# A change to a kernel

A Trainium2 kernel in raw Bass. Each change is traced through the code before it is run; then its result is given, and at the end why.

## The inputs

From the reference program:

~~~python
D_MODEL = 1024
BATCH = 1
SEQ = 512
DEPTH = 1
GLA_HEADS = 4
GLA_DK = 128
GLA_DV = 128
GLA_RANK = 16
GLA_TAU = 16.0
GLA_CHUNK = 64
CONV_CH = D_MODEL // 2
CONV_K = 3
SWA_Q_HEADS = 8
SWA_KV_HEADS = 2
SWA_HEAD_DIM = 64
SWA_WINDOW = 128
D_FF = 2816
FFN_CONV_K = 3
N_BRANCH = 3
EPS = 1e-6
MIX_SIZES = (
    GLA_HEADS * GLA_DK,
    GLA_HEADS * GLA_DK,
    GLA_HEADS * GLA_DV,
    GLA_HEADS * GLA_DV,
    GLA_RANK,
    CONV_CH,
    CONV_CH,
    CONV_CH,
    SWA_Q_HEADS * SWA_HEAD_DIM,
    SWA_KV_HEADS * SWA_HEAD_DIM,
    SWA_KV_HEADS * SWA_HEAD_DIM,
    N_BRANCH * D_MODEL,
)
D_IN_TOTAL = sum(MIX_SIZES)
DEPTH_2 = 2
ATTN_HEADS = 8
ATTN_HEAD_DIM = 64
ATTN_WIDTH = ATTN_HEADS * ATTN_HEAD_DIM
IDX_HEADS = 4
IDX_HEAD_DIM = 64
MAX_TOPK = 256
Q_BLOCK = 128
HGRN_HEADS = 4
HGRN_KEY_DIM = 128
HGRN_VAL_DIM = 128
HGRN_F_WIDTH = HGRN_HEADS * HGRN_KEY_DIM
HGRN_WIDTH = HGRN_HEADS * HGRN_VAL_DIM
HGRN_CHUNK = 64
D_FF_2 = -(-8 * D_MODEL // (3 * 256)) * 256
def setup_inputs(seed=0):
    out = dict(first_inputs(seed))
    for name, value in second_inputs(seed + 1).items():
        if name != "x":
            out[name + "_2"] = value
    return out
def setup_inputs(seed=0):
    import zlib
    import numpy as np
    out = dict(_drawn_inputs(seed))
    spreads = {}
    factors = {'gla_b_alpha': 8.0,
     'gla_norm_g': 7.172,
     'swa_sinks': 8.0,
     'g_ffn': 3.686,
     'norm_mix_2': 5.458,
     'norm_ffn_2': 4.767,
     'q_norm_2': 8.0,
     'k_norm_2': 8.0,
     'hgrn_norm_2': 8.0,
     'hgrn_lower_bound_2': 6.152}
    for name, (base, spread) in spreads.items():
        noise = np.random.default_rng([zlib.crc32(name.encode()), seed]).standard_normal(out[name].shape)
        drawn = base * np.exp(spread * noise) if base else spread * noise
        out[name] = __import__('jax').numpy.asarray(drawn.astype(out[name].dtype))
    for name, factor in factors.items():
        out[name] = (out[name] * factor).astype(out[name].dtype)
    return out
~~~

## The kernel

This version passes the check below. Parts that the changes do not touch are left out, as marked.

~~~python
from contextlib import ExitStack
import concourse.bass as bass
from concourse import mybir
import numpy as np
F32 = mybir.dt.float32
F32R = mybir.dt.float32r
I32 = mybir.dt.int32
U8 = mybir.dt.uint8
ALU = mybir.AluOpType
ACT = mybir.ActivationFunctionType
AX = mybir.AxisListType.X
P = 128
# ... lines 13 to 31 left out
TOPK = 128
# ... lines 33 to 146 left out
        self.y_out = sem("y_out")
        self.out_stored = sem("out_stored")
        self.act_chain = sem("act_chain")
        self.dve_chain = sem("dve_chain")
class Place:
    def __init__(self):
        self.p = self.q = self.hi = self.merged = 0
        self.fresh = 0
        self.bare = 0
        self.hold = None
def weight_panels(a):
    out = []
    def cols(w, c0, rows=None):
        r0, nk = rows or (0, w.shape[0] // P)
        v = w[r0 * P:(r0 + nk) * P, :].rearrange("(k p) n -> p k n", p=P)
        width = 256 if nk > 4 or rows else 512
        out.append((v[:, :, c0:c0 + width], nk, width))
    def merge(w, gates, wy, between=None):
        for j in range(2):
            cols(w, gates + 512 * j)
            if j == 0 and between:
                cols(w, between)
            cols(w, gates + 512 * j + 256)
            cols(wy, 512 * j)
    def ffn(w_up, w_down):
        for step, third in FFN_STEPS:
            i0 = sum(THIRDS[:third])
            if step == "up":
                for i in range(i0, i0 + THIRDS[third]):
                    cols(w_up, 256 * i)
                    cols(w_up, D_FF + 256 * i)
            else:
                for m in range(DC // 2):
                    cols(w_down, 256 * m, (2 * i0, 2 * THIRDS[third]))
    w = a["w_in"][0]
    for c in (C_GK, C_GK + 256, C_GA, C_GQ, C_GQ + 256, C_GV, C_GV + 256):
        cols(w, c)
    for j in range(2):
        for c in (C_CX, C_CC, C_CB):
            cols(w, c + 256 * j)
    for c in (C_SQ, C_SQ + 256, C_SK, C_GR):
        cols(w, c)
    for b, wy, between in ((1, "w_conv_o", C_GR + 256), (0, "w_gla_o", None), (2, "w_swa_o", None)):
        merge(w, C_GATE + b * D, a[wy][0], between)
    for m in range(4):
        cols(a["w_o"][0], 256 * m)
    ffn(a["w_up"][0], a["w_down"][0])
    for l in range(LAYERS):
        w = a["w_in_2"][l]
        for c in (C_HF, C_HQ, C_HF + 256, C_HQ + 256, C_HI, C_HI + 256,
                  C_IK, C_IQ, C_AQ, C_AQ + 256, C_AK, C_AK + 256, C_AV, C_AV + 256, C_HG, C_HG + 256):
            cols(w, c)
        merge(w, C_G2 + D, a["w_proj_hgrn_2"][l])
        merge(w, C_G2, a["w_proj_attn_2"][l])
        for m in range(4):
            cols(a["w_out_2"][l], 256 * m)
        ffn(a["w_ffn_in_2"][l], a["w_ffn_out_2"][l])
    return out
FFN_STEPS = (("up", 0), ("up", 1), ("down", 0), ("up", 2), ("down", 1), ("down", 2))
CORE_UNITS = NT * H // 2
SIDE_CORE_1 = 2 * 3 * 4 + 2 * 4 + 4 + 1
SIDE_CORE_2 = 2 + 5 + 4 * 5 + 1 + 5 + 4 + 4
MERGE_STEPS = 2 * (4 + 4 + 4)
SIDE_POST_1 = (4, 8)
# ... lines 211 to 220 stand in the diff
SLOPES = [2.0 ** -(h + 1) for h in range(AH)]
LOW_PIECE = 512
BARE_MIX_1, BARE_CONV, BARE_MIX_2, BARE_FFN = 2, 4, 4, 2
SHADOW = {(2, False): (2, 6), (4, False): (2, 2, 2, 2), (4, True): (0, 1, 2, 2, 3)}
def core_steps(total, unit, slot):
    second = 2 if total >= 5 * CORE_UNITS else 1
    return (1, second, share(total - (3 + second) * CORE_UNITS, CORE_UNITS, unit), 1, 1)[slot]
def share(total, parts, i):
    return total * (i + 1) // parts - total * i // parts
def build_program(nc, a, out):
    panels = weight_panels(a)
    n_panels = len(panels)
    ctx = ExitStack()
    with ctx:
        def sb(name, shape, dt=F32):
            return ctx.enter_context(nc.sbuf_tensor(name, shape, dt))
        xT = sb("xT", [P, DC, T])
        uh = sb("uh", [P, DC, T], F32R)
        ul_at = (nc.sbuf_base + 31) // 32 * 32
        ul = sb("ul", [P, DC, T], F32R)
        ring = (nc.sbuf_base + 31) // 32 * 32
        raw = [sb(f"raw{i}", [P, 2048]) for i in range(3)]
        wh = [sb(f"wh{i}", [P, 2048], F32R) for i in range(3)]
        tmp = [sb(f"tmp{i}", [P, 2, T]) for i in range(4)]
        const = sb("const", [P, N_CONST])
        summask = sb("summask", [P, N_SUM * P], F32R)
        pairmask = sb("pairmask", [P, LEVELS + 1, P], U8)
        ones = sb("ones", [P, P])
        vec = sb("vec", [P, N_VEC])
        vech = sb("vech", [P, N_VEC])
        top8 = sb("top8", [P, 8])
        stat = sb("stat", [P, 16])
        fconv = sb("fconv", [P, 3, 2 * FC])
        small = sb("small", [P, 64])
        cosT = sb("cosT", [P, T])
        sinT = sb("sinT", [P, T])
        walpha_at = (nc.sbuf_base + 31) // 32 * 32
        walpha = sb("walpha", [RANK, MIX])
        sinks = sb("sinks", [P, AH])
        iw = sb("iw", [P, NT, 4])
        ident, blk, rot = const[:, K_ID:K_ID + P], const[:, K_BLK:K_BLK + P], const[:, K_ROT:K_ROT + P]
        causal = const[:, K_CAUS:K_CAUS + P]
        dist = const[:, K_DIST:K_DIST + 2 * P]
        psum = ctx.enter_context(nc.psum_tensor("psum", [P, 8, T], F32))
        pair = [psum[:, 0:2, :], psum[:, 2:4, :]]
        X = [psum[:, 4 + b, :] for b in range(4)]
        X4 = psum[:, 4:8, :]
        arena = (nc.sbuf_base + 31) // 32 * 32
        def at(name, kib, shape, dt=F32):
            return nc.alloc_sbuf_tensor_at(name, shape, dt, offset=arena + int(kib * 1024))
        wl = [nc.alloc_sbuf_tensor_at(f"wl{i}", [P, 2048], F32R, offset=ring + 8192 * i) for i in range(3)]
        brh = [at(f"brh{b}", k, [P, MC, T], F32R) for b, k in enumerate((0, 63, 16))]
        brl = [at(f"brl{b}", k + 8, [P, MC, T], F32R) for b, k in enumerate((0, 63, 16))]
        gk = at("gk", 0, [P, H, T])
        lg = at("lg", 8, [P, H, T])
        gq = at("gq", 16, [P, H, T])
        gv = at("gv", 24, [P, NT, MIX])
        dec = at("dec", 32, [P, 2, N_SUM, P])
        cdec = at("cdec", 32, [P, 2, 5, P])
        chunkmask = at("chunkmask", 37, [P, P], U8)
        csum = at("csum", 38, [P, 4 * P], F32R)
        lth = at("lth", 41, [P, 2, 2, P], F32R)
        ltl = at("ltl", 43, [P, 2, 2, P], F32R)
        attT = at("attT", 45, [P, 2, P])
# ... lines 285 to 326 left out
        scale = at("scale", 67, [P, T])
# ... lines 328 to 335 left out
        assert arena + 79 * 1024 <= nc.sbuf_usable_end, (arena, nc.sbuf_usable_end)
# ... lines 337 to 349 left out
        def take_on(side, steps):
            for _ in range(steps):
                next(side)
# ... lines 353 to 369 left out
        def _(pe):
# ... lines 371 to 382 left out
            def ended():
                return sum(1 for end in panel_end if end)
# ... lines 385 to 470 left out
            def core(side, total, logs=0):
# ... lines 472 to 484 left out
                for u in range(CORE_UNITS):
                    m, hp = u // 2, u % 2
                    tok = slice(m * P, (m + 1) * P)
                    if u == 0:
                        take_on(side, core_steps(total, u, 0))
# ... lines 490 to 492 left out
                    for i in range(2):
                        if i > 0:
                            if u > 0:
                                take_on(side, core_steps(total, u, 0))
# ... lines 497 to 506 left out
                    take_on(side, core_steps(total, u, 1))
# ... lines 508 to 524 left out
                    take_on(side, core_steps(total, u, 2))
                    take_on(side, core_steps(total, u, 3))
# ... lines 527 to 540 left out
                    take_on(side, core_steps(total, u, 4))
# ... lines 542 to 544 left out
            def core_chunked(side, total):
# ... lines 546 to 553 left out
                for u in range(CORE_UNITS):
                    m, hp = u // 2, u % 2
                    if u == 0:
                        take_on(side, core_steps(total, u, 0))
# ... lines 558 to 568 left out
                    take_on(side, (core_steps(total, u, 0) if u > 0 else 0) + core_steps(total, u, 1))
# ... lines 570 to 582 left out
                    take_on(side, core_steps(total, u, 2) + core_steps(total, u, 3))
# ... lines 584 to 597 left out
                    take_on(side, core_steps(total, u, 4))
# ... lines 599 to 720 left out
            def side_core_2():
                yield from project(uh, ul, (0,))
                yield from project(uh, ul)
                queries = n.q - 1
                dst = new_pair()
                mm(dst[:, 0, :], rot, ik[:], start=True, stop=True)
                for m in range(NT):
                    ins = nc.tensor.transpose(dst[:, 1, 4 * m:4 * m + 4], iwT[:, m * P:(m + 1) * P], ident[HD:HD + 4, HD:HD + 4])
                ins.then_inc(S.pair_full, 1)
                pe.wait_ge(pair_free[queries % 2], queries // 2 + 1)
                turn(iq, rot)
                yield
                for j in range(4):
                    yield from project(uh, ul)
                    mine = n.q - 1
                    dst = new_pair()
                    pe.wait_ge(S.squared, t.up(S.squared))
                    for i in range(2):
                        ins = mm(dst[:, i, :], blk, qksq[:, i, :], start=True, stop=True)
                    ins.then_inc(S.pair_full, 1)
                    pe.wait_ge(pair_free[mine % 2], mine // 2 + 1)
                    turn(qk_pair[j], rot_gain[j // 2])
                    yield
                    if j == 0:
                        index(1)
                        yield
                yield from project_tokens()
                index(2)
                yield
                yield from project_tokens()
                yield from project(uh, ul)
# ... lines 752 to 794 left out
            for l in range(LAYERS):
# ... lines 796 to 803 left out
                core(side_core_2(), SIDE_CORE_2, 2 * l)
# ... lines 805 to 840 left out
        def _(act):
# ... lines 842 to 870 left out
            def wait_steps(k):
                for _ in range(k):
                    yield
# ... lines 874 to 955 left out
            def core(scale, side, total):
                def copy_logs(u):
                    act.wait_ge(S.lg_T, t.up(S.lg_T))
                    fn(lth[:, u % 2, :, :], X[0][:, 0:2 * P].rearrange("p (h f) -> p h f", h=2), ACT.Copy,
                       scale=scale).then_inc(S.lt_hi, 1)
                copy_logs(0)
                for u in range(CORE_UNITS):
                    n.hold = t.up(S.lev_ready, LEVELS)
                    for i in range(2):
                        if i > 0:
                            take_on(side, core_steps(total, u, 0))
                        act.wait_ge(S.sums_done, t.up(S.sums_done))
                        fn(dec[:, i, :, :].rearrange("p (b l) t -> p b (l t)", b=3), X4[:, 1:4, 0:3 * P],
                           ACT.Exp).then_inc(S.dec_done, 1)
                    if u + 1 < CORE_UNITS:
                        copy_logs(u + 1)
                    take_on(side, core_steps(total, u, 1))
                    act.wait_ge(S.kd_T, t.up(S.kd_T))
                    nc.scalar.copy(kdt[:], X[0][:, 0:2 * P].rearrange("p (h f) -> p h f", h=2)).then_inc(S.kdt_done, 1)
                    n.hold = None
                    take_on(side, core_steps(total, u, 2) + core_steps(total, u, 3))
                    if u + 1 < CORE_UNITS:
                        n.hold = t.at["lev_ready"] + LEVELS
                    take_on(side, core_steps(total, u, 4))
                finish(side)
            def core_chunked(scale, side, total):
# ... lines 982 to 986 left out
                for u in range(CORE_UNITS):
# ... lines 988 to 994 left out
                    take_on(side, core_steps(total, u, 0) + core_steps(total, u, 1))
# ... lines 996 to 998 left out
                    take_on(side, core_steps(total, u, 2) + core_steps(total, u, 3))
                    if u + 1 < CORE_UNITS:
                        n.hold = t.at["lev_ready"] + 2
                    take_on(side, core_steps(total, u, 4))
# ... lines 1003 to 1127 left out
            def ffn(conv, opened, g=None, final=None):
                for step, third in FFN_STEPS:
                    i0 = sum(THIRDS[:third])
# ... lines 1131 to 1186 left out
            def side_core_2():
# ... lines 1188 to 1255 left out
            assert len(loads) == N_LOADS
# ... lines 1257 to 1293 left out
            for l in range(LAYERS):
# ... lines 1295 to 1338 left out
                core(1.0, side_core_2(), SIDE_CORE_2)
# ... lines 1340 to 1359 left out
        def _(dve):
# ... lines 1361 to 1366 left out
            def wait_steps(k):
                for _ in range(k):
                    yield
            def passed(steps):
                yield from wait_steps(steps - 1)
                next_pair()
                yield
            def low(dst, src, high, sem=S.dve_chain):
                v.tensor_tensor(dst, src, high.bitcast(F32), ALU.subtract).then_inc(sem, 1)
                dve.wait_ge(sem, t.up(sem))
            def gather(s, final=False, first=False):
                dve.wait_ge(S.n_square, t.up(S.n_square))
                for b in range(2 if final else 1):
                    a = tmp[(s + 2) % 4] if first else tmp[s % 2 + 2 * b]
                    signal = S.dve_chain if final and b == 0 else S.n_part
                    if s == 0:
                        v.tensor_tensor(sqsum[:, b, :], a[:, 0, :], a[:, 1, :], ALU.add).then_inc(signal, 1)
                    else:
                        v.tensor_tensor(sqsum[:, b, :], sqsum[:, b, :], a[:, 0, :], ALU.add).then_inc(S.dve_chain, 1)
                        dve.wait_ge(S.dve_chain, t.up(S.dve_chain))
                        v.tensor_tensor(sqsum[:, b, :], sqsum[:, b, :], a[:, 1, :], ALU.add).then_inc(signal, 1)
                    dve.wait_ge(signal, t.up(signal))
                if s == DC // 2 - 2:
                    t.up(S.n_square, 2)
            def bare_low(s, g, dst=vl):
                for c in (2 * s, 2 * s + 1):
                    dve.wait_ge(S.v_hi, t.up(S.v_hi))
                    v.scalar_tensor_tensor(dst[:, c, :], xT[:, c, :], g(c), vh[:, c, :].bitcast(F32),
                                           ALU.mult, ALU.subtract).then_inc(S.v_lo, 1)
            def full(clipped=None):
                dve.wait_ge(S.pair_full, n.q)
                if n.bare:
                    n.bare -= 1
                    src = pair[(n.q - 1) % 2]
                    signal = S.pair_scaled if clipped is None else S.dve_chain
                    v.tensor_tensor(src, src, scale[:].unsqueeze(1).to_broadcast([P, 2, T]), ALU.mult).then_inc(signal, 1)
                    dve.wait_ge(signal, t.up(signal))
                    if clipped is not None:
                        v.tensor_scalar(clipped, src, 0.0, None, ALU.min).then_inc(S.pair_scaled, 1)
                        dve.wait_ge(S.pair_scaled, t.up(S.pair_scaled))
            def roots(g, bare, final=False, turns=None):
                dve.wait_ge(S.n_root, t.up(S.n_root))
                first = scale1 if final else scale
                v.reciprocal(first[:], root[:]).then_inc(S.dve_chain, 1)
                dve.wait_ge(S.dve_chain, t.up(S.dve_chain))
                if final:
                    v.tensor_tensor(scale[:], X[1], scale1[:], ALU.mult).then_inc(S.dve_chain, 1)
                    dve.wait_ge(S.dve_chain, t.up(S.dve_chain))
                    v.tensor_tensor(scale[:], scale[:], scale1[:], ALU.mult).then_inc(S.n_ratio, 1)
                    dve.wait_ge(S.n_ratio, t.up(S.n_ratio))
                    dve.wait_ge(S.n_root, t.up(S.n_root))
                    v.reciprocal(root[:], root[:]).then_inc(S.dve_chain, 1)
                    dve.wait_ge(S.dve_chain, t.up(S.dve_chain))
                    v.tensor_tensor(scale[:], root[:], scale1[:], ALU.mult).then_inc(S.scale_done, 1)
                    dve.wait_ge(S.scale_done, t.up(S.scale_done))
                n.bare = bare
                return shadow(g, turns or SHADOW[bare, final])
            def shadow(g, turns):
                def scaled(c):
                    v.scalar_tensor_tensor(normed[:, c % 2, :], xT[:, c, :], g(c), scale[:],
                                           ALU.mult, ALU.mult).then_inc(S.n_normed, 1)
                    dve.wait_ge(S.n_normed, t.up(S.n_normed))
                c = 0
                scaled(0)
                for turn in turns:
                    for _ in range(turn):
                        if c + 1 < DC:
                            scaled(c + 1)
                        dve.wait_ge(S.n_hi, t.up(S.n_hi))
# ... lines 1436 to 1442 stand in the diff
                def low_logs(u):
                    dve.wait_ge(S.lt_hi, t.up(S.lt_hi))
                    v.scalar_tensor_tensor(ltl[:, u % 2, :, :], X[0][:, 0:2 * P].rearrange("p (h f) -> p h f", h=2), scale,
                                           lth[:, u % 2, :, :].bitcast(F32), ALU.mult, ALU.subtract).then_inc(S.lt_lo, 1)
                low_logs(0)
                for u in range(CORE_UNITS):
# ... lines 1449 to 1454 stand in the diff
                    if u + 1 < CORE_UNITS:
                        low_logs(u + 1)
                    v.tensor_tensor(dec[:, :, LEVELS + 1, :], dec[:, :, LEVELS + 1, :], gk[:, heads, tok],
                                    ALU.mult).then_inc(S.kd_ready, 1)
                    v.tensor_tensor(dec[:, :, LEVELS, :], dec[:, :, LEVELS, :], gq[:, heads, tok], ALU.mult)
                    for l in range(LEVELS):
                        w = P >> (l + 1)
                        form = lambda x: x.rearrange("p h (g two w) -> p h g two w", two=2, w=w)
                        e, q, k = form(dec[:, :, l, :]), form(gq[:, heads, tok]), form(gk[:, heads, tok])
                        for part, x in ((1, q), (0, k)):
                            ins = v.tensor_tensor(e[:, :, :, part, :], e[:, :, :, part, :], x[:, :, :, part, :], ALU.mult)
                        ins.then_inc(S.lev_ready, 1)
                    take_on(side, core_steps(total, u, 1))
                    dve.wait_ge(S.att_done, t.up(S.att_done))
                    v.copy_predicated(attT[:], pairmask[:, LEVELS, :].unsqueeze(1).to_broadcast([P, 2, P]),
                                      X[1][:, 0:2 * P].rearrange("p (h t) -> p h t", h=2)).then_inc(S.dve_chain, 1)
                    dve.wait_ge(S.dve_chain, t.up(S.dve_chain))
                    for l in range(LEVELS):
                        if l - 1 in LEVEL_ENDS:
                            dve.wait_ge(S.att_done, t.up(S.att_done))
                        w = P >> (l + 1)
                        mask = odd_blocks(pairmask[:, l, :], l).unsqueeze(1).to_broadcast([P, 2, P // (2 * w), w])
                        dst = attT[:].rearrange("p h (g two w) -> p h g two w", two=2, w=w)[:, :, :, 1, :]
                        signal = S.pairs_done if l == LEVELS - 1 else S.dve_chain
                        v.copy_predicated(dst, mask, level_scores(l)).then_inc(signal, 1)
                        dve.wait_ge(signal, t.up(signal))
                    take_on(side, core_steps(total, u, 2))
                    take_on(side, core_steps(total, u, 3))
                    dve.wait_ge(S.out_done, t.up(S.out_done))
                    v.tensor_copy(gq[:, heads, tok], X[0][:, 0:2 * P].rearrange("p (h t) -> p h t", h=2)).then_inc(S.out_read, 1)
                    dve.wait_ge(S.kv_done, t.up(S.kv_done))
                    kv = X[1][:, 0:2 * P].rearrange("p (h f) -> p h f", h=2)
                    if m == 0:
                        v.tensor_copy(state[:, heads, :], kv).then_inc(S.state_done, 1)
                    else:
                        for i in range(2):
                            h = 2 * hp + i
                            ins = v.scalar_tensor_tensor(state[:, h, :], state[:, h, :], decay[:, i:i + 1], kv[:, i, :],
                                                         ALU.mult, ALU.add)
                        ins.then_inc(S.state_done, 1)
                    dve.wait_ge(S.state_done, t.up(S.state_done))
                    take_on(side, core_steps(total, u, 4))
                finish(side)
            def core_chunked(scale, side, total):
                v.memset(attT[:], 0.0).then_inc(S.dve_chain, 1)
                dve.wait_ge(S.dve_chain, t.up(S.dve_chain))
                decay = small[:, 20:22]
                def low_logs(u):
                    dve.wait_ge(S.lt_hi, t.up(S.lt_hi))
                    v.scalar_tensor_tensor(ltl[:, u % 2, :, :], X[0][:, 0:2 * P].rearrange("p (h f) -> p h f", h=2), scale,
                                           lth[:, u % 2, :, :].bitcast(F32), ALU.mult, ALU.subtract).then_inc(S.lt_lo, 1)
                low_logs(0)
                for u in range(CORE_UNITS):
                    m, hp = u // 2, u % 2
                    tok, heads = slice(m * P, (m + 1) * P), slice(2 * hp, 2 * hp + 2)
                    take_on(side, core_steps(total, u, 0))
                    dve.wait_ge(S.dec_done, t.up(S.dec_done))
                    v.tensor_copy(decay, cdec[:, :, C_CUM, P - 1]).then_inc(S.dve_chain, 1)
                    dve.wait_ge(S.dve_chain, t.up(S.dve_chain))
                    if u + 1 < CORE_UNITS:
                        low_logs(u + 1)
                    def scaled(slot, x):
                        return v.tensor_tensor(cdec[:, :, slot, :], cdec[:, :, slot, :], x[:, heads, tok], ALU.mult)
                    scaled(C_REST, gk).then_inc(S.kd_ready, 1)
                    half = lambda x, part: x[:, :, part * (P // 2):(part + 1) * (P // 2)]
# ... lines 1520 to 1525 left out
                    take_on(side, core_steps(total, u, 1))
# ... lines 1527 to 1532 left out
                    take_on(side, core_steps(total, u, 2) + core_steps(total, u, 3))
# ... lines 1534 to 1546 left out
                    take_on(side, core_steps(total, u, 4))
# ... lines 1548 to 1572 left out
            def indexed_post(g, side, side_steps, selection):
# ... lines 1574 to 1576 left out
                score_keys(NT - 1)
                take_on(selection, SELECT_POST)
# ... lines 1579 to 1581 left out
            def attention(blocks, sink, side, first_steps, side_steps, selection=None):
# ... lines 1583 to 1631 left out
                for i, (m, p) in enumerate(HEAD_PAIRS):
# ... lines 1633 to 1635 left out
                    if selection and i < SELECT_LATE[1]:
                        take_on(selection, share(*SELECT_LATE, i))
# ... lines 1638 to 1640 left out
                t.up(S.pt_done, sum(len(head_turns(blocks, len(HEAD_PAIRS) - k)) for k in (1, 2)))
# ... lines 1642 to 1697 left out
            def ffn(conv, opened, g=None, final=False):
                for step, third in FFN_STEPS:
                    i0 = sum(THIRDS[:third])
# ... lines 1701 to 1737 left out
            def score_keys(m):
                sc = scores[m - 1]
                for j in range(2):
                    next_pair()
                    dve.wait_ge(pair_free[(n.q - 1) % 2], (n.q - 1) // 2 + 1)
                    for i in range(2):
                        r, wt = index_tiles(m)[j][:, i, :], iw[:, m, 2 * j + i:2 * j + i + 1]
                        signal = S.i_scored if m == 2 and i + j == 2 else S.dve_chain
                        if i + j == 0:
                            v.tensor_scalar(sc, r, wt, None, ALU.mult).then_inc(signal, 1)
                        else:
                            v.scalar_tensor_tensor(sc, r, wt, sc, ALU.mult, ALU.add).then_inc(signal, 1)
                        dve.wait_ge(signal, t.up(signal))
                own = sc[:, m * P:]
                v.tensor_tensor(own, own, causal, ALU.add).then_inc(S.dve_chain, 1)
                dve.wait_ge(S.dve_chain, t.up(S.dve_chain))
            def select(m):
                sc = scores[m - 1]
                for r in range(TOPK // 8):
# ... lines 1757 to 1760 left out
                    if r == TOPK // 8 - 1 and m != 2:
# ... lines 1762 to 1799 left out
                yield from passed(4)
                yield from wait_steps(3)
                src = next_pair()
                dve.wait_ge(S.pair_full, n.q)
                v.tensor_copy(sk[0:HD, 0, :], src[0:HD, 0, :])
                v.tensor_copy(sk[HD:P, 0, :], src[0:HD, 0, :])
                v.tensor_copy(sk[0:HD, 1, :], src[HD:P, 0, :])
                dve.wait_ge(S.sv_copied, 1)
                v.tensor_copy(sk[HD:P, 1, :], src[HD:P, 0, :]).then_inc(pair_free[(n.q - 1) % 2], 1)
                yield
                yield from passed(1)
            def side_core_2(l, selection):
                def sine(dst):
                    src = next_pair()
                    dve.wait_ge(S.pair_full, n.q)
                    v.tensor_tensor(dst, src, sinT[:].unsqueeze(1).to_broadcast([P, 2, T]),
                                    ALU.mult).then_inc(pair_free[(n.q - 1) % 2], 1)
                    dve.wait_ge(pair_free[(n.q - 1) % 2], (n.q - 1) // 2 + 1)
                def cosines(j):
                    x = qk_pair[j]
                    v.scalar_tensor_tensor(x, x, gains_of(l)[j // 2], cosT[:].unsqueeze(1).to_broadcast([P, 2, T]),
                                           ALU.mult, ALU.mult).then_inc(S.dve_chain, 1)
                    dve.wait_ge(S.dve_chain, t.up(S.dve_chain))
                    v.tensor_tensor(x, x, tmp[2][:], ALU.add).then_inc(S.dve_chain, 1)
                    dve.wait_ge(S.dve_chain, t.up(S.dve_chain))
                def normed(j):
                    dve.wait_ge(S.r_root, t.up(S.r_root))
                    newton(tmp[1][:], tmp[0][:])
                    v.tensor_tensor(qk_pair[j], qk_pair[j], tmp[3][:], ALU.mult).then_inc(S.r_normed, 1)
                    dve.wait_ge(S.r_normed, t.up(S.r_normed))
                yield
                src = next_pair()
                dve.wait_ge(S.pair_full, n.q)
                v.tensor_copy(ik[0:HD, :], src[0:HD, 0, :])
                v.tensor_copy(ik[HD:P, :], src[0:HD, 0, :])
                v.tensor_copy(iwT, src[HD:HD + 4, 0, :]).then_inc(pair_free[(n.q - 1) % 2], 1)
                dve.wait_ge(pair_free[(n.q - 1) % 2], (n.q - 1) // 2 + 1)
                yield
                v.tensor_tensor(ikcos[:], ik[:], cosT[:], ALU.mult).then_inc(S.dve_chain, 1)
                dve.wait_ge(S.dve_chain, t.up(S.dve_chain))
                yield
                yield from wait_steps(2)
                next_pair()
                queries = n.q - 1
                yield
                next_pair()
                turned = n.q - 1
                sine(tmp[2][:])
                yield
                yield from wait_steps(2)
                dve.wait_ge(pair_free[turned % 2], turned // 2 + 1)
                v.tensor_tensor(ik[:], tmp[1][:, 0, :], sinT[:], ALU.mult).then_inc(S.dve_chain, 1)
                dve.wait_ge(S.dve_chain, t.up(S.dve_chain))
                v.tensor_tensor(ik[:], ik[:], ikcos[:], ALU.add).then_inc(S.dve_chain, 1)
                dve.wait_ge(S.dve_chain, t.up(S.dve_chain))
                dve.wait_ge(pair_free[queries % 2], queries // 2 + 1)
                v.tensor_tensor(iq[:], iq[:], cosT[:].unsqueeze(1).to_broadcast([P, 2, T]), ALU.mult).then_inc(S.dve_chain, 1)
                dve.wait_ge(S.dve_chain, t.up(S.dve_chain))
                v.tensor_tensor(iq[:], iq[:], tmp[2][:], ALU.add).then_inc(S.rope_done, 1)
                dve.wait_ge(S.rope_done, t.up(S.rope_done))
                yield
                next_pair()
                yield
                for j in range(4):
# ... lines 1864 to 1873 stand in the diff
                    next_pair()
                    yield
                    if j == 0:
                        score_keys(1)
                        yield
                score_keys(2)
                yield
                yield from wait_steps(2)
                take_on(selection, SELECT_CORE[0])
                yield
                yield from passed(1)
                yield from wait_steps(3)
                next_pair()
                take_on(selection, SELECT_CORE[1])
                yield
            def gains_of(l):
                return small[:, 9 + l:10 + l], vech[:, V_KN + l:V_KN + l + 1]
            def turns_with_gains(l):
                for by, g in zip(rot_gain, gains_of(l)):
                    v.tensor_scalar(by, rot, g, None, ALU.mult).then_inc(S.dve_chain, 1)
                    dve.wait_ge(S.dve_chain, t.up(S.dve_chain))
            v.memset(ones[:], 1.0).then_inc(S.dve_chain, 1)
            dve.wait_ge(S.dve_chain, t.up(S.dve_chain))
            v.memset(small[:, 0:1], EPS).then_inc(S.dve_chain, 1)
            dve.wait_ge(S.dve_chain, t.up(S.dve_chain))
            def copy_x(s):
                for c in (2 * s, 2 * s + 1):
                    dve.wait_ge(S.x_T, t.up(S.x_T))
                    v.tensor_copy(xT[:, c, :], X[c % 4]).then_inc(S.x_copied, 1)
                    dve.wait_ge(S.x_copied, t.up(S.x_copied))
            copy_x(0)
            copy_x(1)
            dve.wait_ge(S.vec_T, t.up(S.vec_T))
            v.tensor_copy(fconv[:].rearrange("p k c -> p (k c)"), pair[0][:, 1, 0:6 * FC]).then_inc(S.dve_chain, 1)
            dve.wait_ge(S.dve_chain, t.up(S.dve_chain))
            v.tensor_copy(vec[:], pair[0][:, 0, 0:N_VEC]).then_inc(S.vec_ready, 1)
            dve.wait_ge(S.vec_ready, t.up(S.vec_ready))
            v.tensor_scalar(vech[:], vec[:], -0.5, None, ALU.mult).then_inc(S.dve_chain, 1)
            dve.wait_ge(S.dve_chain, t.up(S.dve_chain))
            v.tensor_scalar(sinks[:], sinks[:], -1.0, None, ALU.mult).then_inc(S.dve_chain, 1)
            dve.wait_ge(S.dve_chain, t.up(S.dve_chain))
            v.tensor_tensor(small[:, 32:40], vec[:, V_GFIN:V_GFIN + DC], vec[:, V_NMIX:V_NMIX + DC], ALU.mult).then_inc(S.dve_chain, 1)
            dve.wait_ge(S.dve_chain, t.up(S.dve_chain))
            gains = lambda v0: (lambda c: vec[:, v0 + c:v0 + c + 1])
            for s in range(DC // 2):
                if s > 1:
                    copy_x(s)
                if s > 0:
                    bare_low(s - 1, gains(V_GMIX), vl_first)
            bare_low(DC // 2 - 1, gains(V_GMIX), vl_first)
            for s in range(DC // 2 - 1):
                gather(s, first=True)
            opened = roots(gains(V_GMIX), BARE_MIX_1, turns=(2, 3, 3))
            for j in range(2):
                src = next_pair()
                dve.wait_ge(S.pair_full, n.q)
                v.tensor_tensor(gk[:, 2 * j:2 * j + 2, :], src, scale[:].unsqueeze(1).to_broadcast([P, 2, T]),
                                ALU.mult).then_inc(pair_free[(n.q - 1) % 2], 1)
                dve.wait_ge(pair_free[(n.q - 1) % 2], (n.q - 1) // 2 + 1)
                next(opened)
            src = next_pair()
            dve.wait_ge(S.pair_full, n.q)
            v.tensor_tensor(gaT[:], src[0:RANK, 0, :], scale[0:RANK, :], ALU.mult).then_inc(pair_free[(n.q - 1) % 2], 1)
            dve.wait_ge(pair_free[(n.q - 1) % 2], (n.q - 1) // 2 + 1)
            next(opened)
            n.bare = 0
            dve.wait_ge(S.masks_in, 32)
            v.tensor_copy(summask[:], mrow[:, 0:N_SUM * P]).then_inc(S.dve_chain, 1)
            dve.wait_ge(S.dve_chain, t.up(S.dve_chain))
            v.tensor_copy(pairmask[:].rearrange("p l t -> p (l t)"),
                          mrow[:, N_SUM * P:(N_SUM + LEVELS + 1) * P]).then_inc(S.dve_chain, 1)
            dve.wait_ge(S.dve_chain, t.up(S.dve_chain))
# ... lines 1946 to 1978 left out
            for _ in range(4):
                next_pair()
            dve.wait_ge(S.trig_done, t.up(S.trig_done))
            for j in range(2):
                dve.wait_ge(S.soft_done, t.up(S.soft_done))
                for i in range(2):
                    c = 2 * j + i
                    v.tensor_scalar(tmp[2 * j + 1][:, i, :], X[c], vec[:, V_GLAB + c:V_GLAB + c + 1], 0.0,
                                           ALU.add, ALU.min).then_inc(S.dve_chain, 1)
                    dve.wait_ge(S.dve_chain, t.up(S.dve_chain))
                signal = S.lg_ready if j else S.dve_chain
                v.tensor_tensor(lg[:, 2 * j:2 * j + 2, :], tmp[2 * j + 1][:], tmp[2 * j][:], ALU.subtract).then_inc(signal, 1)
                dve.wait_ge(signal, t.up(signal))
            core_chunked(1.0 / GLA_TAU, side_core_1(), SIDE_CORE_1)
            side = merge_two()
            core_post(V_GLAN, False, side, SIDE_POST_1)
            attention(lambda m: (max(m - 1, 0), m + 1), True, side, *SIDE_WINDOW)
            finish(merge(late, last=True))
            gain_first = lambda c: small[:, 32 + c:33 + c]
            residual(gains(V_GFFN))
            ffn(True, roots(gains(V_GFFN), BARE_CONV), gain_first, True)
            v.tensor_scalar(small[:, 1:5], small[:, 1:5], 2.0 ** -60, None, ALU.max).then_inc(S.dve_chain, 1)
            dve.wait_ge(S.dve_chain, t.up(S.dve_chain))
            for l in range(LAYERS):
                opened = roots(gain_first if l == 0 else gains(V_NMIX + DC * l), BARE_MIX_2, l == 0)
                for j in range(2):
                    next(opened)
                    src = next_pair()
                    ta, tb = tmp[2 * j], tmp[2 * j + 1]
                    if l == 0:
                        full(clipped=tb[:])
                    else:
                        full()
                        dve.wait_ge(pair_free[(n.q - 1) % 2], (n.q - 1) // 2 + 1)
                        for i in range(2):
                            c = 2 * j + i
                            lo, span = small[:, 1 + c:2 + c], small[:, 5 + c:6 + c]
                            signal = S.decay_up if i else S.dve_chain
                            v.tensor_scalar(ta[:, i, :], ta[:, i, :], span, lo, ALU.mult, ALU.add).then_inc(signal, 1)
                            dve.wait_ge(signal, t.up(signal))
                        for i in range(2):
                            c = 2 * j + i
                            span = small[:, 5 + c:6 + c]
                            v.tensor_scalar(gk[:, c, :], tb[:, i, :], span, None, ALU.mult).then_inc(S.dve_chain, 1)
                            dve.wait_ge(S.dve_chain, t.up(S.dve_chain))
                    next(opened)
                    next_pair()
                    full()
                if l == 0:
                    dve.wait_ge(S.scale_T, 1)
                    v.tensor_copy(small[:, 40:44], X[2].rearrange("p (m t) -> p m t", m=NT)[:, :, 0]).then_inc(S.scale_cols, 1)
                    next(opened)
                for j in range(2 if l == 0 else 0):
                    dve.wait_ge(S.soft_done, t.up(S.soft_done))
                    v.tensor_tensor(lg[:, 2 * j:2 * j + 2, :], tmp[2 * j + 1][:], tmp[2 * j][:], ALU.subtract).then_inc(S.dve_chain, 1)
                    dve.wait_ge(S.dve_chain, t.up(S.dve_chain))
                turns_with_gains(l)
                v.memset(small[:, 31:32], 0.0).then_inc(S.lg_ready, 1)
                dve.wait_ge(S.lg_ready, t.up(S.lg_ready))
                for _ in range(2):
                    next_pair()
                for c in range(DC if l == 0 else 0):
                    v.scalar_tensor_tensor(xT[:, c, :], xT[:, c, :], vec[:, V_GFIN + c:V_GFIN + c + 1], scale1[:],
                                           ALU.mult, ALU.mult).then_inc(S.dve_chain, 1)
# ... lines 2043 to 2049 stand in the diff
                indexed_post(V_HN + l, side, SIDE_POST_2, selection)
                attention(lambda m: (0, m + 1), False, side, *SIDE_SPARSE, selection)
                finish(merge(late, last=True))
                residual(gains(V_NFFN + DC * l))
                ffn(False, roots(gains(V_NFFN + DC * l), BARE_FFN), gains(V_NMIX + DC * (l + 1)) if l + 1 < LAYERS else None)
            for i in range(2 * NT):
                m, half = i // 2, i % 2
                dve.wait_ge(S.y_T, t.up(S.y_T))
                v.tensor_copy(xtok[:, m, MIX * half:MIX * (half + 1)], X[i % 4]).then_inc(S.y_out, 1)
                dve.wait_ge(S.y_out, t.up(S.y_out))
N_LOADS = 17
MAGIC = 1.5 * 2.0 ** 23
TWO_PI = (6.28125, 0.0019350051879882812, 3.0199159819304e-07)
PI = 3.1415925
def shape_constants():
    f = np.float32
    c = np.zeros((P, N_CONST), f)
    i = np.arange(P)
    c[:, K_ID:K_ID + P] = np.eye(P)
    c[:, K_BLK:K_BLK + P] = i[:, None] // HD == i[None, :] // HD
    half = HD // 2
    for o in range(P):
        if o % HD < half:
            c[o + half, K_ROT + o] = -1.0
        else:
            c[o - half, K_ROT + o] = 1.0
    c[:, K_CAUS:K_CAUS + P] = np.where(i[None, :] <= i[:, None], 0.0, NEG)
    d = P + i[:, None] - np.arange(2 * P)[None, :]
    c[:, K_DIST:K_DIST + 2 * P] = np.where((d >= 0) & (d < P), d, FAR)
    c[:, K_INV] = (10000.0 ** (-(2.0 * (i % half)) / HD)).astype(f)
    j, t = i[:, None], i[None, :]
    sums, pairs = [], []
    for l in range(LEVELS):
        w = P >> (l + 1)
        odd = (t // w) % 2 == 1
        start = (t // w) * w
        sums.append(np.where(odd, (j >= start) & (j <= t), (j > t) & (j < start + w)))
        pairs.append(((j // w) % 2 == 0) & (t // w == j // w + 1))
    sums += [j <= t, j > t]
    pairs.append(j == t)
    ref = (t // GLA_CHUNK) * GLA_CHUNK + GLA_CHUNK // 2 - 1
    pairs.append((j // GLA_CHUNK == t // GLA_CHUNK) & (j <= t))
    pairs.append(1 * ((j > ref) & (j <= t)) - 1 * ((j > t) & (j <= ref)))
    return c, np.concatenate([x.astype(f) for x in sums + pairs], 1)
_INS = ['x', 'g_mix', 'w_in', 'gla_w_alpha', 'gla_b_alpha', 'gla_norm_g', 'conv_w', 'swa_sinks', 'w_gla_o',
        'w_conv_o', 'w_swa_o', 'w_o', 'g_ffn', 'w_up', 'ffn_conv_w', 'w_down', 'g_final', 'positions_2', 'w_in_2',
        'w_proj_attn_2', 'w_proj_hgrn_2', 'w_out_2', 'norm_mix_2', 'norm_ffn_2', 'q_norm_2', 'k_norm_2',
        'hgrn_norm_2', 'hgrn_lower_bound_2', 'w_ffn_in_2', 'w_ffn_out_2']
def kernel(**inputs):
    import concourse.bacc as bacc
    from concourse.bass_utils import run_bass_kernel_spmd
    nc = bacc.Bacc("TRN2", target_bir_lowering=False, num_devices=1)
    arrays, aps = {}, {}
    given = {name: np.ascontiguousarray(inputs[name]) for name in _INS}
    given.update(zip(("c_const", "c_masks"), shape_constants()))
    for name, x in given.items():
        arrays[f"in_{name}"] = x
        aps[name] = nc.dram_tensor(f"in_{name}", x.shape, mybir.dt.from_np(x.dtype), kind="ExternalInput").ap()
    out = nc.dram_tensor("out_0", (1, T, D), F32, kind="ExternalOutput").ap()
    build_program(nc, aps, out)
    r = run_bass_kernel_spmd(nc, [arrays], core_ids=[0])
    return r.results[0]["out_0"]
~~~

## The check

Each version is built for the chip and then run in the instruction-level simulator with its race detector on. The run must end, and the outputs must be finite and agree with the reference within bounds. A version can fail by a data race, a semaphore race, a deadlock, NaN or inf, wrong values, a read of memory that it has not written, or a refusal by the build. The simulator fills memory that was never written with NaN and refuses most reads of bytes that still belong to an earlier tile.

## Change 1, to the kernel above

~~~diff
--- before.py
+++ after.py
@@ -211,10 +211,10 @@
 SIDE_POST_2 = (2, 4)
 SIDE_WINDOW = (1, [7, 9, 9, 10])
 SIDE_SPARSE = (2, [4] * NT)
-SELECT_TURNS, SELECT_CORE, SELECT_POST = (2, 3, 2, 3, 3, 3), (8, 8), 5
+SELECT_UNIT, SELECT_CORE, SELECT_POST = (0, 0, 0, 4, 3, 3, 3, 3), (8, 8), 5
 HEAD_PAIRS = [(m, p) for m in range(NT) for p in range(AH // 2)]
 SELECT_LATE = (TOPK // 8 - SELECT_POST, (NT - 1) * AH // 2 - 1)
-assert sum(SELECT_TURNS) == sum(SELECT_CORE) == TOPK // 8
+assert sum(SELECT_UNIT) == sum(SELECT_CORE) == TOPK // 8
 assert sum(SIDE_POST_1) + SIDE_WINDOW[0] + sum(SIDE_WINDOW[1]) == 2 * MERGE_STEPS
 assert sum(SIDE_POST_2) + SIDE_SPARSE[0] + sum(SIDE_SPARSE[1]) == MERGE_STEPS
 LEVEL_ENDS = (1, 3, 6)
@@ -1436,7 +1436,7 @@
                         low(ul[:, c, :], normed[:, c % 2, :], uh[:, c, :], S.n_lo)
                         c += 1
                     yield
-            def core(scale, side, total):
+            def core(scale, side, total, selection):
                 v.memset(attT[:], 0.0).then_inc(S.dve_chain, 1)
                 dve.wait_ge(S.dve_chain, t.up(S.dve_chain))
                 decay = small[:, 20:22]
@@ -1449,6 +1449,7 @@
                     m, hp = u // 2, u % 2
                     tok, heads = slice(m * P, (m + 1) * P), slice(2 * hp, 2 * hp + 2)
                     take_on(side, core_steps(total, u, 0))
+                    take_on(selection, SELECT_UNIT[u])
                     dve.wait_ge(S.dec_done, t.up(S.dec_done, 2))
                     v.tensor_copy(decay, dec[:, :, LEVELS, P - 1]).then_inc(S.dve_chain, 1)
                     dve.wait_ge(S.dve_chain, t.up(S.dve_chain))
@@ -1864,10 +1865,7 @@
                     next_pair()
                     sine(tmp[2][:])
                     yield
-                    for i in range(2):
-                        if j > 0:
-                            take_on(selection, SELECT_TURNS[2 * (j - 1) + i])
-                        yield
+                    yield from wait_steps(2)
                     cosines(j)
                     yield
                     normed(j)
@@ -2043,7 +2041,7 @@
                     dve.wait_ge(S.dve_chain, t.up(S.dve_chain))
                 dve.wait_ge(S.pair_full, n.q)
                 selection = select_all()
-                core(1.0, side_core_2(l, selection), SIDE_CORE_2)
+                core(1.0, side_core_2(l, selection), SIDE_CORE_2, selection)
                 side = merge(early, first=True)
                 v.tensor_scalar(hidden[:], causal, -1.0, None, ALU.mult).then_inc(S.dve_chain, 1)
                 dve.wait_ge(S.dve_chain, t.up(S.dve_chain))
~~~

### Trace

1. The diff, in order.
   - Hunk 1: `SELECT_TURNS = (2, 3, 2, 3, 3, 3)` becomes `SELECT_UNIT = (0, 0, 0, 4, 3, 3, 3, 3)`, one entry per core unit; the assert follows the name.
   - Hunk 2: the Vector-side `core` gains a parameter `selection`.
   - Hunk 3: each unit runs `take_on(selection, SELECT_UNIT[u])` after side slot 0 and before the `dec_done` wait. It touches `scores`, `top8` and whatever `select` uses.
   - Hunk 4: in the Vector-side `side_core_2`, the two turns that carried selection rounds for j = 1, 2, 3 become `wait_steps(2)`.
   - Hunk 5: the call passes the same generator `selection` to both `side_core_2` and `core`.

2. Counts and arity. `TOPK // 8` is 16. The new tuple sums to 0+0+0+4+3+3+3+3 = 16, and `SELECT_CORE` sums to 16, so the assert holds. `CORE_UNITS` = NT*H//2 = 4*4//2 = 8, and the tuple has 8 entries. The Vector-side `core` is called with four arguments and takes four. The PE and Activation `core` functions are separate local definitions and do not change. No new buffer or operand appears, so there is no space sum to form.

3. Step parity of the side generator. Could the Vector side now drift from the PE side? The old inner loop yielded twice per j, and `yield from wait_steps(2)` yields twice. The number of yields stays the same, and the removed lines contain no wait of their own apart from those inside the selection rounds. Pair numbering does not move.

4. Side steps per unit. `SIDE_CORE_2` = 2+5+20+1+5+4+4 = 41. `core_steps(41, u, .)`: 41 >= 40 gives second = 2, and slot 2 is `share(1, 8, u)`, which is 0 for u = 0..6 and 1 for u = 7. Each unit therefore takes 1, 2, 0, 1, 1 = 5 steps, and unit 7 takes 6; 35 + 6 = 41. After slot 0 the totals are: u = 0: 1, u = 1: 6, u = 2: 11, u = 3: 16, u = 4: 21, u = 7: 36.

5. Numbering the yields of the Vector-side `side_core_2`. The bare yield is 1. The `ik`/`iwT` copy is 2. `ikcos` is 3. Two waiting steps are 4 and 5. The `queries` pair is 6. The `turned` pair with `sine` is 7. Two more waits are 8 and 9. The rope of `ik` and `iq` is 10. `next_pair()` is 11. For j = 0: `sine` 12, waits 13 and 14, `cosines` 15, `normed` with `next_pair` 16, and then `score_keys(1)` runs before yield 17. For j = 1: 18 to 22, j = 2: 23 to 27, j = 3: 28 to 32. `score_keys(2)` is 33, waits 34 and 35, `SELECT_CORE[0]` 36, `passed(1)` 37, waits 38 to 40, `SELECT_CORE[1]` 41. The total of 41 matches the constant, so the numbering is sound.

6. Does the first selection round come after the scores exist? At u = 3 the line `take_on(side, core_steps(total, u, 0))` completes step 16, which ends with `normed(0)` and `next_pair()`. The next line, `take_on(selection, SELECT_UNIT[3])`, issues four selection steps. `score_keys(1)` belongs to step 17, the first of the two steps of slot 1 in the same unit, and it is issued later. In the version before the change, the first rounds sat at j = 1 in steps 19 and 20, after step 17.

7. Which block do those four rounds work on? The body of `select_all` is left out. Before the change, 16 steps ran in j = 1..3, when `score_keys(1)` was the only scoring done, and the other 16 ran after `score_keys(2)`. That placement, with `for r in range(TOPK // 8)`, fits block 1 first and block 2 second. `select(m)` takes `sc = scores[m - 1]`, so the early rounds address `scores[0]`.

8. What happens to the four rounds? The generator is consumed once, so they are not repeated. `score_keys(1)` then starts with `v.tensor_scalar(sc, r, wt, None, ALU.mult)`, which overwrites the whole of `sc`, and adds the other heads and the causal term. Whatever rounds 0 to 3 removed from the stale contents is lost. Only rounds 4 to 15 act on real scores: 12 * 8 = 96 keys per query in place of 128. Rows of block 1 have 129 to 256 causal keys, so up to 32 eligible keys per row are treated differently in the attention.

9. Could the early read fail as a different kind first? The address of `scores` and the rounds' instructions are in left-out lines. If these bytes were never written in layer 0, the simulator gives NaN or refuses the read; the arena is reused heavily by the first block, so stale finite data is more plausible. A race with another engine's last use of the bytes would need an unseen overlay. The rounds and `score_keys(1)` share the Vector engine. The Trainium skill's page on VectorE warns that its per-op drain does not make a read after write safe without a semaphore; the printed scoring lines wait after each write, and the waits of the rounds are not printed.

10. Later order. By step 35, units 3 to 6 have taken 4+3+3+3 = 13 rounds. At u = 7, slot 0 runs step 36, which takes 8: three of block 1 and five of block 2. `score_keys(2)` ran at step 33 (u = 6, slot 3), so block 2 is scored in time. Then `SELECT_UNIT[7]` takes 3 more, and step 41 takes 8. The total is 32 and nothing of blocks 1 and 2 is left over. No generator re-enters itself, because `core` calls `selection` only when `side` is suspended.

11. Deadlock? The early rounds sit before the `dec_done` wait of unit 3. The four non-final rounds address Vector-owned scores; the conditional on `r == TOPK // 8 - 1` does not reach them, so no cycle shows in the printed lines.

12. Forecast. The placement in unit 3 is one side step too early on every schedule: four rounds consume `scores[0]` before `score_keys(1)` writes it, and that write discards their effect. The likely first symptom is finite output with a wrong key selection for block 1. An uninitialised read or a race at the bytes of `scores` is possible but rests on unseen addresses, so it ranks lower.

Verdict before the run: it gives wrong values (chance of passing: 5 in 100).

### Result

The version read memory that it had not written, or went out of bounds.

~~~text
RuntimeError: Attempt to read data for sbuf tensor score1_81 (id: 66) accessed memory that's potentially conflicting with
  - walpha (line 236, 
~~~

## Trying a fix

Step 6 of the trace found this order. The message names `score1_81` (id 66), likely the tile behind `scores[0]`; it says the bytes read still belong to `walpha`, whose line 236 is given before the text is cut. Block 1's scoring had not yet written them.

~~~diff
--- before.py
+++ after.py
@@ -212,5 +212,5 @@
 SIDE_WINDOW = (1, [7, 9, 9, 10])
 SIDE_SPARSE = (2, [4] * NT)
-SELECT_UNIT, SELECT_CORE, SELECT_POST = (0, 0, 0, 4, 3, 3, 3, 3), (8, 8), 5
+SELECT_UNIT, SELECT_CORE, SELECT_POST = (0, 0, 0, 0, 5, 5, 6, 0), (8, 8), 5
 HEAD_PAIRS = [(m, p) for m in range(NT) for p in range(AH // 2)]
 SELECT_LATE = (TOPK // 8 - SELECT_POST, (NT - 1) * AH // 2 - 1)
~~~

Unit 4 selects after side step 21, so `score_keys(1)` in step 17 has written its tile. The sum stays 5 + 5 + 6 = 16 over eight entries. All block 1 rounds end after step 31, before `score_keys(2)` in step 33, as before the change. The left-out body of `select` may still conflict with its new place among the unit's instructions, but the printed waits show no cycle. Chance of passing: 88 in 100.

The patched version passed the check.

The run confirms that block 1's rounds pass the check once they start in unit 4; it was not run on a chip. The patch cures the order fault and keeps selection in the unit loop. It gives up the shares of units 3 and 7, so 5, 5 and 6 rounds fall in units 4 to 6. Placing the `take_on` after side slot 1 would be another place to mend, untested.

## Why change 1 failed

The rule comes from the check: most reads of bytes that still belong to an earlier tile are refused, and this one was. Before the change the rounds stood under `if j > 0`, at step 19 at the earliest, behind the waited writes of `score_keys(1)` in step 17, and that protected them.

The failing version's order would be wrong on a chip too (not run): if the left-out rounds work on `sc` as the trace infers, they would use stale bytes, then `score_keys(1)` would overwrite `sc`.

The trace in hindsight. The trace reached the misplaced rounds in steps 6 to 8, but steps 9 and 12 misjudged which failure comes first. Step 9 says "stale finite data is more plausible", as if reuse of memory made old bytes readable. The check refuses most reads of bytes that still belong to another tile, and that refusal at the early read comes ahead of any output comparison. The printed `walpha_at = (nc.sbuf_base + 31) // 32 * 32` before `walpha` also hinted that a later tensor is likely placed there, outside the arena.

Step 10 puts `score_keys(2)` at "u = 6, slot 3". Slot 0 ends at step 31 and slot 1 takes two steps, so step 33 is in slot 1. Its conclusion stands.

To carry over. When work moves from a side generator into the unit loop, number the steps and place each buffer's first write against its first consumer. If the consumer comes first and the bytes still belong to another tile, forecast a refused read before wrong values under this checker, which refuses most such reads, even where that tile's old data is finite. If the bytes already belong to the same tile from an earlier write, this refusal does not apply, and wrong values are the forecast.
